# A change to a kernel

A Trainium2 kernel in Tile. Each change is traced through the code before it is run; then its result is given, and at the end why.

## The inputs

From the reference program:

~~~python
D_MODEL = 1024
BATCH = 1
SEQ = 256
DEPTH = 2
HEAD_DIM = 64
A_HEADS = 8
A_KV = 2
B_HEADS = 8
B_KV = 2
C_HEADS = 16
D_FF = 2816
GRID_W = 64
Q_BLOCK = 128
WINDOW = 128
NA_KH = 8
NA_KW = 16
ROPE_THETA = 10000.0
EPS = 1e-6
EVEN_IN = (A_HEADS + 2 * A_KV + B_HEADS + 2 * B_KV) * HEAD_DIM
EVEN_OUT = (A_HEADS + B_HEADS) * HEAD_DIM
ODD_IN = 3 * C_HEADS * HEAD_DIM
ODD_OUT = C_HEADS * HEAD_DIM
NEG_INF = -1e30
kernel_name = "hybrid_axial_window_neighbourhood_encoder"
_drawn_inputs = setup_inputs
def setup_inputs(seed: int = 0) -> dict:
    key = jax.random.key(seed)
    ks = iter(jax.random.split(key, 32))
    f32 = jnp.float32
    n_even = (DEPTH + 1) // 2
    n_odd = DEPTH // 2
    def w(shape, fan_in):
        return jax.random.normal(next(ks), shape, f32) * (fan_in ** -0.5)
    def gain(shape):
        return 1.0 + 0.1 * jax.random.normal(next(ks), shape, f32)
    return {
        "x": jax.random.normal(next(ks), (BATCH, SEQ, D_MODEL), f32),
        "ffn1_norm": gain((DEPTH, D_MODEL)),
        "ffn1_w_gate": w((DEPTH, D_MODEL, D_FF), D_MODEL),
        "ffn1_w_up": w((DEPTH, D_MODEL, D_FF), D_MODEL),
        "ffn1_w_down": w((DEPTH, D_FF, D_MODEL), D_FF),
        "mix_norm": gain((DEPTH, D_MODEL)),
        "ffn2_norm": gain((DEPTH, D_MODEL)),
        "ffn2_w_gate": w((DEPTH, D_MODEL, D_FF), D_MODEL),
        "ffn2_w_up": w((DEPTH, D_MODEL, D_FF), D_MODEL),
        "ffn2_w_down": w((DEPTH, D_FF, D_MODEL), D_FF),
        "even_w_in": w((n_even, D_MODEL, EVEN_IN), D_MODEL),
        "a_q_norm": gain((n_even, HEAD_DIM)),
        "a_k_norm": gain((n_even, HEAD_DIM)),
        "b_sink": 0.5 * jax.random.normal(next(ks), (n_even, B_HEADS), f32),
        "even_w_out": w((n_even, EVEN_OUT, D_MODEL), EVEN_OUT),
        "odd_w_qkv": w((n_odd, D_MODEL, ODD_IN), D_MODEL),
        "c_rel_bias": 0.1 * jax.random.normal(next(ks), (n_odd, C_HEADS, 2 * NA_KH - 1, 2 * NA_KW - 1), f32),
        "odd_w_out": w((n_odd, ODD_OUT, D_MODEL), ODD_OUT),
        "final_norm": gain((D_MODEL,)),
    }
def setup_inputs(seed=0):
    import zlib
    import numpy as np
    out = dict(_drawn_inputs(seed))
    spreads = {}
    factors = {'a_q_norm': 7.02, 'a_k_norm': 7.752, 'b_sink': 42.889, 'c_rel_bias': 3.317}
    for name, (base, spread) in spreads.items():
        noise = np.random.default_rng([zlib.crc32(name.encode()), seed]).standard_normal(out[name].shape)
        drawn = base * np.exp(spread * noise) if base else spread * noise
        out[name] = __import__('jax').numpy.asarray(drawn.astype(out[name].dtype))
    for name, factor in factors.items():
        out[name] = (out[name] * factor).astype(out[name].dtype)
    return out
~~~

## The kernel

This version passes the check below. Parts that the changes do not touch are left out, as marked.

~~~python
from contextlib import ExitStack
from functools import partial
import numpy as np
import concourse.bass as bass
import concourse.tile as tile
from concourse import mybir
F32 = mybir.dt.float32
F32R = mybir.dt.float32r
BF16 = mybir.dt.bfloat16
AF = mybir.ActivationFunctionType
ALU = mybir.AluOpType
AX = mybir.AxisListType
PSUM = bass.MemoryType.PSUM
P = 128
T = 256
NT = 2
D = 1024
KD = D // P
FF = 2816
HD = 64
GRID_W = 64
ROWS = T // GRID_W
EPS = 1e-6
THETA = 10000.0
NEG = -1e30
SCALE = HD ** -0.5
FF_CHUNKS = [512, 512, 512, 512, 384, 384]
DOWN = {
    0: "p0 s1 p2 s3 p4 s5 p6 s7 p8 p9 p10",
    2: "p0 s1 p2 s3 p5 p4 s7 p10 s8 p6 p9",
    3: "p0 s1 p2 s3 s5 p4 p7 p10 s8 p6 p9",
    5: "p0 s1 p2 s3 s5 p4 s7 s8 p10 p6 p9",
}
FIT = {"wp": 7, "sum": 3}
RAWS = 3
RATE = {0: 0.58, 2: 0.58, 3: 0.53, 5: 0.63}
DOWN_RATE = {0: 1.22, 2: 1.2, 3: 1.2, 5: 1.2}
ENDS = {0: [0.42, 0], 2: [0.3, 1], 3: [0.35, 0], 5: [0.4, 0]}
EVEN_RATE = [0.38, 0.48, 0.48, 0.48, 0.5]
ODD_RATE = [0.51, 0.41, 0.51, 0.49, 0.51, 0.39, 0.49, 0.51]
HELD = 2
X_WAIT = 5
R_WAIT = 7
GLU_WAIT = 5
NAT_WAIT = 2
ROPE_WAIT = [3, 3]
KB_WAIT = {
    "a": [6, 6],
    "b": [5, 7],
}
KA_WAITS = [[2, 5], [0, 5]]
QA_WAIT = [9, 9]
ROWS, ROWS_WAIT = 4, 30
BIAS_WAIT, BIAS_GAP = 4, [0, 3]
EVEN_GAP = {
    "a": [2, 2, 2, 2, 2, 2, 2, 2],
    "b": [2, 2, 2, 2, 2, 2, 3, 2],
}
ODD_GAP = [[7, 4, 4, 4, 4, 4, 4, 4], [3, 3, 5, 3, 3, 3, 5, 4]]
EVEN_WAITS = {
    "a": [[2, 3, 4, 0], [0, 3, 3, 1, 1, 1], [2, 3, 4, 0], [0, 3, 3, 1, 1, 0], [2, 3, 4, 0], [0, 3, 3, 1, 0, 0], [1, 3, 3, 0], [1, 3, 3, 1, 3, 0]],
    "b": [[1, 3, 3, 0], [0, 3, 2, 0, 0, 2], [1, 3, 2, 0], [0, 3, 0, 0, 3, 2], [2, 3, 2, 2], [0, 3, 2, 0, 0, 1], [0, 3, 2, 0], [0, 2, 2, 0, 0, 1]],
}
ODD_WAITS = [
    [[2, 4, 5, 4], [4, 5, 5, 3, 1, 2], [2, 4, 5, 4], [2, 5, 5, 5, 1, 2], [2, 4, 5, 4], [2, 6, 3, 3, 1, 2], [2, 4, 7, 4], [2, 4, 6, 3, 0, 2]],
    [[0, 2, 4, 4], [4, 3, 3, 5, 0, 3], [0, 4, 4, 4], [4, 3, 3, 6, 0, 2], [0, 4, 4, 6], [4, 2, 3, 5, 0, 2], [0, 4, 4, 4], [4, 2, 1, 5, 0, 0]],
]
WARM = 4
FILL = 2
SQ_WAIT = [10, 13]
AHEAD_START = 8
FIRST = [1, 1, 2, 2, 2]
FILLER = 128
HALF = [slice(0, HD), slice(HD, P)]
ROW = 224
BANKS = {"pj": 2, "s": 3, "o": 1, "tp": 2}
ORDERED = {
    mybir.EngineType.PE, mybir.EngineType.Activation, mybir.EngineType.DVE, mybir.EngineType.SP, mybir.EngineType.Pool
}
class Split:
    def __init__(self, raw, uses, first=False, narrow=False, kind="wp", then=None):
        self.raw, self.first, self.narrow, self.kind, self.then = raw, first, narrow, kind, then
        n = raw.shape[1]
        self.left = sum(uses[i % len(uses)] for i in range(n))
        self.parts, self.made = None, 0
    def step(self):
        return 1 if self.narrow else self.raw.shape[1]
class Piece:
    def __init__(self, split, i):
        self.split, self.i, self.w = split, i, split.raw.shape[-1]
def constants():
    f = np.float32
    def angles(pos, dim):
        inv = f(THETA) ** (-np.arange(0, dim, 2, dtype=f) / f(dim))
        a = pos.astype(f)[:, None] * inv[None, :]
        return np.cos(a), np.sin(a)
    pos = np.arange(T)
    c1, s1 = angles(pos, HD)
    cr, sr = angles(pos // GRID_W, HD // 2)
    cc, sc = angles(pos % GRID_W, HD // 2)
    ax_c = np.concatenate([cr, cr, cc, cc], 1)
    ax_s = np.concatenate([-sr, sr, -sc, sc], 1)
    ro_c = np.concatenate([c1, c1], 1)
    ro_s = np.concatenate([-s1, s1], 1)
    tab = np.stack([ax_c, ax_s, ro_c, ro_s, ro_c * f(SCALE), ro_s * f(SCALE)], 1)
    tab = tab.reshape(NT, P, 6, HD).transpose(1, 0, 2, 3).reshape(P, NT * 6 * HD)
    ident = np.eye(P, dtype=f)
    q = np.arange(P)[:, None]
    k = np.arange(P)[None, :]
    far0 = np.where(k <= q, f(0), f(NEG))
    far1 = np.where(k >= q, f(0), f(NEG))
    col = np.arange(GRID_W)
    start = np.clip(col - 8, 0, GRID_W - 16)
    inside = (col[None, :] >= start[:, None]) & (col[None, :] < start[:, None] + 16)
    near = np.where(inside, f(0), f(NEG))
    near = np.concatenate([near, near], 0)[:, ::-1]
    mats = np.concatenate([ident, near], 1)
    far = np.concatenate([far0, far1], 1)
    return {
        "c_tab": np.ascontiguousarray(tab.astype(f)),
        "c_mats": np.ascontiguousarray(mats.astype(f)),
        "c_far": np.ascontiguousarray(far.astype(f)),
    }
def pairs(stage):
    return [({"p": "plain", "s": "strassen"}[o[0]], int(o[1:])) for o in DOWN[stage].split()]
class Stage:
    def __init__(self, n):
        self.n, self.hT, self.r = n, [[], []], [None, None]
class Trunk:
    def __init__(self, ctx, tc, a, out):
        self.ctx, self.tc, self.nc, self.a, self.out = ctx, tc, tc.nc, a, out
        pool = lambda name, bufs, **kw: ctx.enter_context(tc.tile_pool(name=name, bufs=bufs, **kw))
        self.one = pool("one", 1)
        self.ph = None
        self.raw = pool("raw", RAWS)
        self.wp = pool("wp", FIT["wp"])
        self.two = pool("two", 2)
        self.acc = pool("acc", 1, space=PSUM)
        self.n = 0
        self.rate = RATE[0]
        self.tasks, self.last, self.last_v, self.late = [], [], [EPS] * NT, []
        self.units, self.whole, self.queue, self.due, self.half = self.plan(), [], [], 0, None
        self.live = {kind: 0 for kind in FIT}
    def name(self, s):
        self.n += 1
        return f"{s}_{self.n}"
    def bank(self, tag):
        return self.acc.tile([P, 512], F32, tag=tag, name=self.name(tag), bufs=BANKS[tag])
    def t(self, shape, tag, bufs=1, dtype=F32):
        return self.ph.tile(shape, dtype, tag=tag, name=self.name(tag), bufs=bufs)
    def little(self, shape, tag, bufs=1):
        return self.two.tile(shape, F32, tag=tag, name=self.name(tag), bufs=bufs)
    def phase(self, body, *args):
        with self.tc.tile_pool(name=self.name("phase"), bufs=1, reuse_waits="tile") as self.ph:
            body(*args)
    def spawn(self, gen, wait=0):
        task = [wait, gen]
        self.tasks.append(task)
        return task
    def start(self, gen):
        task = self.spawn(gen)
        self.step(task)
        return task
    def step(self, task):
        try:
            task[0] = next(task[1])
        except StopIteration:
            self.tasks.remove(task)
            task[1] = None
    def finish(self, task):
        while task[1] is not None:
            self.tick(False)
    def tick(self, supply=True):
        self.low()
        for task in list(self.tasks):
            task[0] -= 1
            if task[0] <= 0 and task[1] is not None:
                self.step(task)
        if supply:
            self.due += self.rate
            n = self.whole[0].step() if self.whole else 1
            if self.due >= n and self.room():
                self.due = min(self.due - n, n)
                self.supply()
    def room(self):
        if not self.whole:
            return False
        split = self.whole[0]
        return split.made > 0 or self.live[split.kind] < FIT[split.kind]
    def plan(self):
        a = self.a
        def columns(w2d, spans, units=None, kind="narrow"):
            w = sum(n for _, n in spans)
            k = 0
            for nk in units or (4, 4):
                pieces, o = [], 0
                for c0, n in spans:
                    src = w2d[k * P : (k + nk) * P, c0 : c0 + n].rearrange("(k p) n -> p k n", p=P)
                    pieces.append(((slice(0, P), slice(0, nk), slice(o, o + n)), src))
                    o += n
                yield pieces, nk, w, [2], kind
                k += nk
        def ffn(n, l, stage):
            c0 = 0
            for w in FF_CHUNKS:
                first = stage == 0 and c0 == 0
                yield from columns(a[n + "_w_gate"][l], [(c0, w)], FIRST if first else None, "narrow" if first else "wide")
                yield from columns(a[n + "_w_up"][l], [(c0, w)], None, "wide")
                c0 += w
            for i, (kind, pair) in enumerate(pairs(stage)):
                src = a[n + "_w_down"][l][2 * pair * P : 2 * (pair + 1) * P, :].rearrange("(k p) n -> p k n", p=P)
                uses = [2, 3 if stage == 5 and i >= len(pairs(stage)) - HELD else 2]
                yield [(slice(0, P), src)], 2, D, uses, "wide" if kind == "plain" else kind
        def even():
            w_in, w_out = a["even_w_in"][0], a["even_w_out"][0]
            for spans in ([(512, 256), (1280, 256)], [(768, 512)], [(0, 512)]):
                yield from columns(w_in, spans)
            for g in (1, 0):
                for nh in range(2):
                    pieces = []
                    for s in range(2):
                        r0 = g * 512 + s * 256
                        src = w_out[r0 : r0 + 256, nh * 512 : nh * 512 + 512].rearrange("(j p) n -> p j n", p=HD)
                        pieces.append((slice(64 * s, 64 * s + 64), src))
                    yield pieces, 4, 512, [2], "narrow"
        def odd():
            w_qkv, w_out = a["odd_w_qkv"][0], a["odd_w_out"][0]
            for g in range(2):
                for i in (1, 0, 2):
                    yield from columns(w_qkv, [(i * D + g * 512, 512)])
            for g in range(2):
                for nh in range(2):
                    src = w_out[g * 512 : g * 512 + 512, nh * 512 : nh * 512 + 512].rearrange("(j p) n -> p j n", p=P)
                    yield [(slice(0, P), src)], 4, 512, [2], "narrow"
# ... lines 235 to 240 left out
    def load(self):
# ... lines 242 to 245 left out
        if nk * w > 512:
            raw = self.raw.tile([P, nk, w], F32, tag="raw", name=self.name("raw"))
# ... lines 248 to 252 left out
        if kind == "strassen":
            self.coming(self.strassen(raw, halves))
        else:
            views = [halves(raw[:, k, :]) for k in range(nk)] if w == D else [raw[:, k : min(k + 2, nk), :] for k in range(0, nk, 2)]
            self.coming([Split(view, uses, n == 0, kind == "narrow") for n, view in enumerate(views)])
    def coming(self, splits):
        self.whole += splits
        self.queue += [Piece(split, i) for split in splits for i in range(split.raw.shape[1])]
    def strassen(self, raw, halves):
        add = lambda o, x, y: self.nc.vector.tensor_tensor(o, x, y, op=ALU.add)
        first, second = halves(raw[:, 0, :]), halves(raw[:, 1, :])
        b21, b22, b11, b12 = (t[:, i, :] for t in (first, second) for i in range(2))
        two = self.t([P, 2, 512], "two")
        flat = raw.rearrange("p k n -> p (k n)")
        def all_sums():
            add(two, second[:, 1:2, :].to_broadcast([P, 2, 512]), halves(flat[:, 512:1536]))
            add(b12, two[:, 1, :], b22)
            add(b11, b12, b21)
        return [
            Split(second[:, 0:1, :], [1], True, then=all_sums),
            Split(first, [1]),
            Split(two, [1], kind="sum"),
            Split(second, [1], kind="sum"),
        ]
    def supply(self):
        self.low()
        if not self.whole:
            return
        split = self.whole[0]
        _, a, w = split.raw.shape
        if split.parts is None:
            if split.first:
                self.load()
            if split.kind == "wp":
                split.parts = [self.wp.tile([P, 2, 512], F32R, tag=n, name=self.name(n)) for n in ("hi", "lo")]
            else:
                split.parts = [self.t([P, 2, 512], n, FIT["sum"], F32R) for n in ("shi", "slo")]
            split.parts = [t[:, :a, :w] for t in split.parts]
            self.live[split.kind] += 1
        sl = slice(split.made, split.made + split.step())
        self.high_part(split.parts[0][:, sl], split.raw[:, sl])
        split.made = sl.stop
        self.half = (split, sl)
        if split.made == a:
            self.whole.pop(0)
    def low(self, eng=None):
        if self.half is None:
            return
        split, sl = self.half
        self.half = None
        hi, lo = split.parts
        self.low_part(lo[:, sl], split.raw[:, sl], hi[:, sl], eng)
        if split.then is not None:
            split.then()
            split.then = None
    def take(self, n):
        while len(self.queue) < n:
            self.load()
        got, self.queue = self.queue[:n], self.queue[n:]
        return got
    def mm(self, ps, lh, piece, first, last, sl=slice(None), on=False):
        split = piece.split
        while split.made <= piece.i:
            self.supply()
        if self.half is not None and self.half[0] is split and self.half[1].stop > piece.i:
            self.low()
        (h, l), (wh, wl) = lh, (t[:, piece.i, sl] for t in split.parts)
        mm = partial(self.nc.tensor.matmul, skip_group_check=on)
        mm(ps, h, wh, start=first, stop=False)
        mm(ps, h, wl, start=False, stop=False)
        mm(ps, l, wh, start=False, stop=last)
        split.left -= 1
        self.live[split.kind] -= split.left == 0
        self.tick()
    def high_part(self, hi, src):
        self.nc.scalar.activation(hi, src, AF.Copy)
    def low_part(self, lo, src, hi, eng=None):
        (eng or self.nc.vector).tensor_tensor(lo, src, hi.bitcast(F32), op=ALU.subtract)
    def rstd(self, ss, n, width):
        nc = self.nc
        v = self.two.tile([P, 16], F32, tag="var", name=self.name("var"))
        nc.vector.tensor_scalar(v[:, :n], ss, 1.0 / width, EPS, op0=ALU.mult, op1=ALU.add)
        r = self.two.tile([P, 16], F32, tag=f"rstd{n}", name=self.name("rstd"), bufs=4)
        nc.gpsimd.tensor_tensor(r[:, :n], v[:, :n], self.mhalf[:, :n], op=ALU.pow)
        return r
    def row_rstd(self, tt, dest):
        nc = self.nc
        ss = self.two.tile([P, 2], F32, tag="ss", name=self.name("ss"))
        for i in range(2):
            sq = self.one.tile([P, 512], F32, tag="sq", name=self.name("sq"))
            nc.scalar.activation(sq, self.x[tt][:, i * 512 : i * 512 + 512], AF.Square, accum_out=ss[:, i : i + 1])
            yield 1
        s = self.two.tile([P, 1], F32, tag="s1", name=self.name("s1"))
        nc.vector.tensor_tensor(s, ss[:, 0:1], ss[:, 1:2], op=ALU.add)
        dest[tt] = self.rstd(s, 1, D)[:, 0:1]
    def part_h(self, tb, tt, i, k, j):
        hi = self.one.tile([P, P], F32R, tag=f"hT{tt}{k}h", name=self.name("th"))
        lo = self.one.tile([P, P], F32R, tag=f"hT{tt}{k}l", name=self.name("tl"))
        gain = self.gains[:, i * KD + k : i * KD + k + 1]
        self.nc.scalar.activation(hi, tb[:, j * P : j * P + P], AF.Copy, scale=gain)
        return hi, lo
    def part_l(self, tb, tt, i, k, j, hl):
        gain = self.gains[:, i * KD + k : i * KD + k + 1]
        self.nc.vector.scalar_tensor_tensor(
            hl[1], tb[:, j * P : j * P + P], gain, hl[0].bitcast(F32), op0=ALU.mult, op1=ALU.subtract
        )
    def prepare(self, tt, i, half, dest):
        nc = self.nc
        tb = self.bank("tp")
        for j in range(4):
            b = half * 4 + j
            nc.tensor.transpose(tb[:, j * P : (j + 1) * P], self.x[tt][:, b * P : (b + 1) * P], self.ident)
        yield 1
        his = [self.part_h(tb, tt, i, half * 4 + j, j) for j in range(4)]
        yield 1
        for j, hl in enumerate(his):
            self.part_l(tb, tt, i, half * 4 + j, j, hl)
        dest += his
    def ready(self, tt):
        while len(self.now.hT[tt]) < KD:
            self.tick(False)
        return self.now.hT[tt]
    def rstd_of(self, tt):
        while self.now.r[tt] is None:
            self.tick(False)
        return self.now.r[tt]
    def turned(self, src, n=4):
        tb = self.bank("tp")
        for i in range(n):
            self.nc.tensor.transpose(tb[:, i * P : (i + 1) * P], src[:, i * P : (i + 1) * P], self.ident)
        return tb
    def split_psum(self, tb, n, tag, dest):
        hi = self.t([P, n, P], f"{tag}h", 1, F32R)
        lo = self.t([P, n, P], f"{tag}l", 1, F32R)
        flat = lambda t: t.rearrange("p a b -> p (a b)")
        self.high_part(flat(hi), tb[:, : n * P])
        yield 1
        self.low_part(flat(lo), tb[:, : n * P], flat(hi))
        dest += [(hi[:, i, :], lo[:, i, :]) for i in range(n)]
    def stack_q(self, tb, tag, bufs, dest):
        X = [self.t([P, 4 * P], f"{tag}{s}", bufs, F32R) for s in range(2)]
        for s in range(2):
            self.high_part(X[s][HALF[s]], tb[HALF[s]])
        yield 1
        for s in range(2):
            self.low_part(X[s][HALF[1 - s]], tb[HALF[s]], X[s][HALF[s]])
        dest += [[X[s][:, b * P : b * P + P] for s in range(2)] for b in range(4)]
    def stack_k(self, tb, Z, X):
        for s in range(2):
            self.high_part(Z[s][HALF[s]], tb[HALF[s]])
        yield 1
        for s in range(2):
            self.nc.gpsimd.tensor_copy(X[s][HALF[1 - s]], Z[s][HALF[s]].bitcast(F32))
            self.low_part(X[s][HALF[s]], tb[HALF[s]], Z[s][HALF[s]])
    def keys_tiles(self, shape, name, bufs=1):
        Z, X = ([self.t(shape, f"{name}{kind}{s}", bufs, F32R) for s in range(2)] for kind in "zx")
        for s in range(2):
            self.nc.gpsimd.memset(Z[s][HALF[1 - s]].bitcast(F32), 0.0)
        return Z, X
    def project(self, hT, pieces, tag):
        ps = self.bank(tag)
        n = len(pieces)
        for k in range(n):
            self.mm(ps[:, : pieces[k].w], hT[k], pieces[k], k == 0, k == n - 1)
        return ps
    def add_to_x(self, tt, sl, ps, scale, last=True):
        nxt = self.next
        if nxt.n < 6:
            yield 1
        x = self.x[tt][:, sl.start : sl.start + ps.shape[-1]]
        self.nc.vector.scalar_tensor_tensor(x, ps, scale, x, op0=ALU.mult, op1=ALU.add)
        if last:
            self.after(tt, sl, nxt)
    def first_gates(self, W):
        nc, now = self.nc, self.now
        ps = [self.bank("s") for _ in range(NT)]
        turned = []
        def turn(j):
            banks = [self.bank("pj" if j % 2 else "tp") for _ in range(NT)]
            for tt in range(NT):
                for i in range(2):
                    k = 2 * j + i
                    nc.tensor.transpose(banks[tt][:, i * P : i * P + P], self.x[tt][:, k * P : k * P + P], self.ident)
            return banks
        def parts(j, banks):
            for i in range(2):
                self.supply()
                if i == 0 and j == 0:
                    now.hT = [[self.part_h(banks[tt], tt, 0, 0, 0)] for tt in range(NT)]
                self.low(nc.gpsimd if i == 1 else nc.vector)
            for i in range(2):
                k = 2 * j + i
                for tt in range(NT):
                    if k > 0:
                        now.hT[tt].append(self.part_h(banks[tt], tt, 0, k, i))
                    self.part_l(banks[tt], tt, 0, k, i, now.hT[tt][k])
        banks = turn(0)
        for _ in range(FILL):
            self.warm()
        parts(0, banks)
        self.due = -AHEAD_START * RATE[0]
        for tt in range(NT):
            self.spawn(self.row_rstd(tt, now.r), SQ_WAIT[tt])
        for k in range(KD):
            for tt in range(NT):
                self.mm(ps[tt], now.hT[tt][k], W[k], k == 0, k == KD - 1)
            if k % 2 == 0 and k + 2 < KD:
                parts(k // 2 + 1, turn(k // 2 + 1))
        return ps
    def ffn(self):
        nc = self.nc
        self.rate = RATE[self.now.n]
        gT = [{}, {}]
        down = pairs(self.now.n)
        tasks = []
        paired = {2 * pair: [] for kind, pair in down if kind == "strassen"}
        sums = {}
        def silu(tt, w, g, s):
            yield 1
            nc.scalar.activation(s[:, :w], g[:, :w], AF.Silu, scale=self.rstd_of(tt))
        def glu(tt, f0, w, u, s):
            yield 1
            m = self.t([P, 512], "glu", 2)
            nc.vector.scalar_tensor_tensor(m[:, :w], u[:, :w], self.now.r[tt], s[:, :w], op0=ALU.mult, op1=ALU.mult)
            yield GLU_WAIT
            n = w // P
            tb = self.turned(m, n)
            yield 1
            pairs = [f for f in range(f0, f0 + n) if f in paired and f + 1 < f0 + n]
            parts = []
            for f in pairs:
                yield from quarters(tt, f, tb, f - f0)
            if tt == 1 and f0 + n - 2 in pairs:
                n -= 1
            yield from self.split_psum(tb, n, f"g{tt}_{f0}_", parts)
            for j, part in enumerate(parts):
                gT[tt][f0 + j] = part
            for f in pairs if tt == 1 else []:
                yield from sums_of(f)
        def quarters(tt, f, tb, at):
            block = lambda i: tb[:, (at + i) * P : (at + i + 1) * P]
            if tt == 0:
                paired[f] = self.t([P, 4, P], "quarters")
                nc.scalar.activation(paired[f][:, 0:2, :].rearrange("p a b -> p (a b)"), tb[:, at * P : (at + 2) * P], AF.Copy)
                return
            q = paired[f]
            nc.scalar.activation(q[:, 2, :], block(0), AF.Copy)
            yield 1
            nc.vector.tensor_tensor(
                q[:, 3:1:-1, :], block(1).unsqueeze(1).to_broadcast([P, 2, P]), q[:, 1:3, :], op=ALU.subtract
            )
        def sums_of(f):
            k = paired[f]
            nc.vector.tensor_tensor(k[:, 1, :], k[:, 2, :], k[:, 1, :], op=ALU.subtract)
            nc.vector.tensor_tensor(k[:, 0, :], k[:, 1, :], k[:, 0, :], op=ALU.add)
            yield 1
            hi, lo = (self.t([P, 4, P], f"k{f}{p}", 1, F32R) for p in "hl")
            self.high_part(hi, k)
            yield 1
            self.low_part(lo, k, hi)
            sums[f] = [(hi[:, i, :], lo[:, i, :]) for i in (3, 2, 1, 0)]
        f0 = 0
        for ci, w in enumerate(FF_CHUNKS):
            G = self.take(KD)
            S = []
            if self.now.n + ci == 0:
                both = self.first_gates(G)
            for tt in range(NT):
                g = both[tt] if self.now.n + ci == 0 else self.project(self.ready(tt), G, "s")
                S.append(self.t([P, 512], "silu", 2))
                self.start(silu(tt, w, g, S[tt]))
            U = self.take(KD)
            for tt in range(NT):
                u = self.project(self.now.hT[tt], U, "pj")
                tasks.append(self.start(glu(tt, f0, w, u, S[tt])))
            f0 += w // P
        W = {}
        parts = [[slice(0, 512), slice(512, 1024)] for _ in range(NT)]
        if self.next.n == 6:
            self.last_gain = self.t([P, D], "last_gain")
            self.nc.sync.dma_start(self.last_gain, self.a["final_norm"].partition_broadcast(P))
            parts[1] = [slice(0, 512), slice(512, 896), slice(896, 1024)]
        Y = [[self.bank(("o", "pj")[i] if tt == 0 else "s") for i in range(2)] for tt in range(NT)]
        begun = set()
        def use(f, tt, sl, last=False, to=None):
            while f not in gT[tt]:
                self.tick(False)
            i = sl.start // 512
            at = slice(sl.start % 512, (sl.stop - 1) % 512 + 1)
            if to is not None:
                self.mm(to, gT[tt][f], W[f][i], f == held[0], last, at)
                return
            self.mm(Y[tt][i][:, at], gT[tt][f], W[f][i], (tt, i) not in begun, last, at)
            begun.add((tt, i))
        M = {}
        def seven(pair, first, last):
            b11, b21, b22, t7, t5, t8, t6 = self.take(7)
            if first:
                for task in tasks:
                    self.finish(task)
                self.rate = DOWN_RATE[self.now.n]
            f = 2 * pair
            while f not in sums:
                self.tick(False)
            def temp(name, tag, lh, piece):
                if first:
                    M[name] = self.bank(tag)
                self.mm(M[name], lh, piece, first, last)
# ... lines 561 to 568 left out
        def combine():
            op = nc.vector.scalar_tensor_tensor
            x = lambda tt, i: self.x[tt][:, i * 512 : i * 512 + 512]
            more = lambda o, y: nc.vector.tensor_tensor(o, o, y, op=ALU.add)
            yield 1
            c = self.t([P, 512], "silu", 2)
            nc.scalar.activation(c, M["1"], AF.Copy, scale=0.5)
            op(x(0, 0), M["1"], 0.5, x(0, 0), op0=ALU.mult, op1=ALU.add)
            yield 1
            v = self.t([P, 512], "silu", 2)
            op(v, M["6"], 0.5, c, op0=ALU.mult, op1=ALU.add)
            yield 1
            w = self.t([P, 512], "glu", 2)
            op(w, M["7"], -0.5, v, op0=ALU.mult, op1=ALU.add)
            yield 1
            y = self.t([P, 512], "silu", 2)
            op(y, M["5"], 0.5, v, op0=ALU.mult, op1=ALU.subtract)
            yield 1
            more(x(0, 1), y)
            z = self.t([P, 512], "glu", 2)
            yield 1
            op(z, M["5"], 0.5, w, op0=ALU.mult, op1=ALU.subtract)
            yield 1
            more(x(1, 0), w)
# ... lines 593 to 595 left out
        for i, (kind, pair) in enumerate(down[:-HELD]):
            if kind == "strassen":
                seven(pair, i == order[0], i == order[-1])
                if i == order[-1]:
                    self.start(combine())
                    self.rate, self.due = ENDS[self.now.n]
                continue
            for f in (2 * pair, 2 * pair + 1):
# ... lines 604 to 610 left out
        held = [f for _, pair in down[-HELD:] for f in (2 * pair, 2 * pair + 1)]
        for f in held:
            W[f] = self.take(2)
        for tt in range(NT):
# ... lines 615 to 619 left out
    def attend(self, qT, has_q, kT, v, has_v, tag, dest, gap, waits, norm, sink=None, bias=None, scale=None):
        nc = self.nc
        pT, sums, exs = {}, {}, {}
        def pair(tt, b0, s):
# ... lines 624 to 628 left out
            S = self.scores(tt, b0, s, qT(tt), kT, sink is not None)
            yield next(wait)
            src, m, by = self.maxima(S, tt, b0, s, sink, bias, scale)
            if e is not None:
                nc.gpsimd.tensor_tensor(e[:, s, :], sink[:, s * 4 + b0 : s * 4 + b0 + 2], m, op=ALU.add)
            yield next(wait)
            p = self.exps(src, m, by, sums[tt, b0][:, s, :])
# ... lines 636 to 647 left out
            O = self.bank("o")[:, : 2 * P]
# ... lines 649 to 651 left out
            yield next(wait)
            yield from self.split_psum(O, 2, f"{tag}{tt}{b0}", dest[tt])
        for tt in range(NT):
            for b0 in (0, 2):
                for s in range(2):
# ... lines 657 to 659 left out
                    yield gap[tt * 4 + b0 + s]
        while len(dest[NT - 1]) < 4:
            yield 1
    def weigh(self, O, b0, v, *pT):
        for i in range(2):
            for kc in range(2):
                for s in range(2):
                    self.nc.tensor.matmul(
                        O[64 * s : 64 * s + 64, i * P : i * P + P],
                        v(b0 + i, s, kc),
                        pT[s][:, i, kc, :],
                        start=(kc == 0),
                        stop=(kc == 1),
                    )
    def scores(self, tt, b0, s, qT, kT, masked):
        nc = self.nc
        S = self.bank("s").rearrange("p (h k) -> p h k", h=2)
        for i in range(2):
            q, (kz, kx) = qT[b0 + i][s], kT(b0 + i)
            nc.tensor.matmul(S[:, i, :], q, kz[s], start=True, stop=False)
            nc.tensor.matmul(S[:, i, :], q, kx[s], start=False, stop=not masked)
            if masked:
                far = 1 - tt
                nc.tensor.matmul(S[:, i, far * P : far * P + P], self.ident16, self.far[tt], start=False, stop=True)
        return S
    def maxima(self, S, tt, b0, s, sink, bias, scale):
        nc = self.nc
        m = self.little([P, 2], "m", 6)
        src, by = S, [1.0, 1.0]
        if bias is None:
            nc.vector.tensor_reduce(m, S, axis=AX.X, op=ALU.max, negate=True)
        else:
            grid = lambda t: t.rearrange("p (m k) -> p m k", k=GRID_W)
            src = self.t([P, 2, T], "p", 4)
            for i in range(2):
                nc.vector.tensor_tensor_reduce(
                    grid(src[:, i, :]), grid(S[:, i, :]), bias(tt, b0 + i, s), 1.0, NEG, ALU.add, ALU.max, m[:, i : i + 1]
                )
            mm = m
            m = self.little([P, 2], "m2", 6)
            nc.vector.tensor_scalar(m, mm, -1.0, None, op0=ALU.mult)
        if scale is not None:
            by = scale(tt, b0, s)
            mm = m
            m = self.little([P, 2], "m2", 6)
            nc.vector.tensor_tensor(m, mm, by, op=ALU.mult)
            by = [by[:, i : i + 1] for i in range(2)]
        if sink is not None:
            sk = sink[:, s * 4 + b0 : s * 4 + b0 + 2]
            mm = m
            m = self.little([P, 2], "m2", 6)
            nc.vector.scalar_tensor_tensor(m, sk, -1.0, mm, op0=ALU.mult, op1=ALU.min)
        return src, m, by
    def exps(self, src, m, by, sums):
        nc = self.nc
        p = self.t([P, 2, T], "p", 4) if src.space == PSUM else src
        for i in range(2):
            nc.scalar.activation(
                p[:, i, :], src[:, i, :], AF.Exp, bias=m[:, i : i + 1], scale=by[i], accum_out=sums[:, i : i + 1]
            )
        return p
    def normalise(self, p, sums, e, eng):
        nc = self.nc
        if e is not None:
            tot = self.little([P, 2], "tot", 6)
            nc.vector.tensor_tensor(tot, sums, e, op=ALU.add)
            sums = tot
        r = self.little([P, 2], "r", 6)
        nc.vector.reciprocal(r, sums)
        for i in range(2):
            eng.tensor_scalar(p[:, i, :], p[:, i, :], r[:, i : i + 1], 1.0, op0=ALU.mult, op1=ALU.mult)
    def transposed(self, p):
        nc = self.nc
        tb = self.bank("tp")
        for i in range(2):
            for kc in range(2):
                o = (i * 2 + kc) * P
                nc.tensor.transpose(tb[:, o : o + P], p[:, i, kc * P : kc * P + P], self.ident)
        return tb
    def rope(self, eng, dst, x, heads, axial, C, S, r=None):
# ... lines 740 to 742 left out
        def times(o, i, t):
            if r is None:
                eng.tensor_tensor(o, i, t, op=ALU.mult)
            else:
                eng.scalar_tensor_tensor(o, i, r, t, op0=ALU.mult, op1=ALU.mult)
        times(t1, x, b(C))
        for ax in range(axial):
# ... lines 750 to 754 left out
        if heads == 8:
            view = lambda t: t.rearrange("p (s j) d -> p s j d", s=2)
            for s in range(2):
                eng.tensor_tensor(dst[:, :, s, :], view(t1)[:, s], view(t2)[:, s], op=ALU.add)
        else:
            eng.tensor_tensor(dst, t1, t2, op=ALU.add)
    def squares(self, x, n, r):
        sq = self.t([P, n, HD], f"sq{n}", 2)
        flat = lambda t: t.rearrange("p a b -> p (a b)")
        self.nc.scalar.activation(flat(sq), flat(x), AF.Square, scale=r)
        return sq
    def head_rstd(self, sq, n):
        ss = self.little([P, n], f"ssq{n}", 2)
        self.nc.vector.tensor_reduce(ss, sq, axis=AX.X, op=ALU.add)
        return self.rstd(ss, n, HD)[:, :n]
    def even(self, sink):
# ... lines 771 to 782 left out
        by = [None, None]
        made = {"a": [], "b": []}
        def keys(g, tt, ps):
            yield 1
# ... lines 787 to 792 left out
            if g == "a":
                sq = self.squares(k, 2, 1.0)
                yield KA_WAITS[tt][0]
                n = self.head_rstd(sq, 2)
                nc.gpsimd.tensor_tensor(k, k, n.unsqueeze(2).to_broadcast([P, 2, HD]), op=ALU.mult)
                yield KA_WAITS[tt][1]
            self.rope(nc.gpsimd, kr, k, 2, axial[g], *tab[g][tt][2:])
            yield KB_WAIT[g][tt]
            tb = self.bank("tp")
# ... lines 802 to 805 left out
        def queries(g, tt, ps):
            yield 1
            r = self.now.r[tt]
            x = ps.rearrange("p (a b) -> p a b", a=8)
            qr = self.t([P, 4, 2, HD], "qr", 2)
            if g == "a":
                sq = self.squares(x, 8, r)
                self.rope(nc.vector, qr, x, 8, axial[g], *tab[g][tt][:2])
                yield QA_WAIT[tt]
                n = self.head_rstd(sq, 8)
                by[tt] = self.little([P, 8], f"by{tt}")
                nc.gpsimd.tensor_scalar(by[tt], n, r, 1.0, op0=ALU.mult, op1=ALU.mult)
            else:
                self.rope(nc.vector, qr, x, 8, axial[g], *tab[g][tt][:2], r)
                yield ROPE_WAIT[tt]
            tb = self.turned(qr.rearrange("p j s d -> p (j s d)"))
            yield 1
            yield from self.stack_q(tb, f"qT{g}{tt}", 1, qT[g][tt])
        def heads(g):
            return self.attend(
                lambda tt: qT[g][tt],
                lambda tt, b0: len(made[g]) > 2 + tt and all(task[1] is None for task in made[g][: 3 + tt]),
                lambda b: kT[g],
                lambda b, s, kc: vv[g][kc][:, s * HD : s * HD + HD],
# ... lines 830 to 833 left out
                EVEN_WAITS[g],
                nc.gpsimd,
                sink=sink if g == "b" else None,
                scale=(lambda tt, b, s: by[tt][:, s * 4 + b : s * 4 + b + 2]) if g == "a" else None,
            )
        def both():
            yield from heads("b")
            yield from heads("a")
        self.rate = next(rates)
        W = self.take(KD)
        for tt in range(NT):
            ps = self.project(self.ready(tt), W, "s")
            for g in "ba":
                made[g].append(self.start(keys(g, tt, ps)))
        attention = None
        for g in "ba":
            self.rate = next(rates)
            W = self.take(KD)
            for tt in range(NT):
                ps = self.project(self.now.hT[tt], W, "pj")
                made[g].append(self.start(queries(g, tt, ps)))
                if attention is None:
                    attention = self.start(both())
        self.out_proj([oT["b"], oT["a"]], attention, rates)
    def out_proj(self, oT, attention, rates):
        for g in range(2):
            self.rate = next(rates)
            W = self.take(8)
# ... lines 862 to 873 left out
    def fetch_row(self, rel, n):
        row = self.little([P, 2, ROW], "rows", ROWS)
        for j in range(2):
            off = 2 * n * 465 + (5 - j) * 31 - 48
            src = bass.AP(rel.tensor, rel.offset + off, [[1, 64], [465, 2], [1, 5 * 31 + 64]])
            self.nc.sync.dma_start(row[64 * j : 64 * j + 64, :, 0 : 5 * 31 + 64], src)
        self.rows.append(row)
    def first_rows(self, rel):
        for n in range(ROWS):
            yield ROWS_WAIT
            self.fetch_row(rel, n)
    def bias_tables(self, rel, tables, read):
        nc = self.nc
        yield BIAS_WAIT
        for n in range(8):
# ... lines 889 to 891 left out
            for i in range(2):
                row = self.rows[n][:, i, :]
                runs = bass.AP(row.tensor, row.offset, [row.ap[0], [31, 6], [1, GRID_W]])
                near = self.near.unsqueeze(1).to_broadcast([P, 6, GRID_W])
                nc.gpsimd.tensor_tensor(bias[:, i], runs, near, op=ALU.add)
                if i == 0:
                    yield BIAS_GAP[n // 4]
# ... lines 899 to 902 left out
    def odd(self, rel):
        nc = self.nc
        rates = iter(ODD_RATE)
        oT, made, groups = [[[], []], [[], []]], [[], []], []
        rs = [None, None]
        tables, read = [], [0] * 8
        self.start(self.bias_tables(rel, tables, read))
        def bias(g, tt, b, s):
            read[4 * g + b] += 1
            return tables[4 * g + b][:, s, 2 - 2 * tt : 6 - 2 * tt, ::-1]
        def natural(i, tt, ps, dst):
            yield 1
            r = self.rstd_of(tt)
            if i == 0 and rs[tt] is None:
                rs[tt] = self.little([P, 1], f"rs{tt}")
                nc.vector.tensor_scalar(rs[tt], r, SCALE, None, op0=ALU.mult)
            nat = self.t([P, 512], "nat", 2)
            nc.scalar.activation(nat, ps, AF.Copy, scale=rs[tt] if i == 0 else r)
# ... lines 921 to 929 left out
        def values(tt, ps, vv):
            yield 1
            v = self.t([P, 512], f"ov{tt}", 2)
            nc.scalar.activation(v, ps, AF.Copy, scale=self.now.r[tt])
            vv.append(v)
        def heads(g, qT, kT, vv):
            return self.attend(
                lambda tt: qT[tt],
                lambda tt, b0: (
                    len(made[g]) > 2 + tt
                    and all(task[1] is None for task in made[g][: 3 + tt])
                    and len(tables) > 4 * g + b0 + 1
                ),
# ... lines 943 to 948 left out
                ODD_WAITS[g],
                nc.vector,
                bias=lambda *at: bias(g, *at),
            )
        def both():
            yield from groups[0]
            while len(groups) == 1:
                yield 1
            yield from groups[1]
        for g in range(2):
# ... lines 959 to 961 left out
            for i in (1, 0, 2):
                self.rate = next(rates)
                W = self.take(KD)
                for tt in range(NT):
# ... lines 966 to 969 left out
                    dst = qT[tt] if i == 0 else kT
                    made[g].append(self.start(natural(i, tt, ps, dst)))
                if i == 0:
                    groups.append(heads(g, qT, kT, vv))
# ... lines 974 to 976 left out
    def after(self, tt, sl, nxt):
        nc = self.nc
        if nxt.n < 6:
            half = sl.start // 512
            self.spawn(self.prepare(tt, nxt.n, half, nxt.hT[tt]), X_WAIT)
            if half == 1:
                self.spawn(self.row_rstd(tt, nxt.r), R_WAIT)
            return
        x, w, done = self.x[tt][:, sl], sl.stop - sl.start, sl.stop == D
        sq = self.t([P, 512], "sq")
        v = self.two.tile([P, 1], F32, tag="last_v", name=self.name("v"), bufs=4)
        if tt == 1 and sl.start == 0:
            nc.scalar.activation(sq, x, AF.Square, scale=D ** -0.5, accum_out=v)
            self.last_v[tt] = v
        else:
            if tt == 1 and not done:
                nc.vector.tensor_scalar(self.last_v[tt], self.last_v[tt], EPS, None, op0=ALU.add)
            nc.vector.tensor_tensor_reduce(sq[:, :w], x, x, 1.0 / D, self.last_v[tt], ALU.mult, ALU.add, v)
            self.last_v[tt] = v
        if done:
            r = self.two.tile([P, 1], F32, tag="last_r", name=self.name("r"))
            nc.gpsimd.tensor_tensor(r, v, self.mhalf[:, 0:1], op=ALU.pow)
        if sl.start and not done:
            self.late.append(sl)
            return
        if not done:
            nc.gpsimd.tensor_tensor(self.last[tt][:, sl], x, self.last_gain[:, sl], op=ALU.mult)
            return
        for part in (*self.late, sl):
            y = self.last[tt][:, part]
            nc.vector.tensor_tensor(y, self.x[tt][:, part], self.last_gain[:, part], op=ALU.mult)
        self.late = []
        out = self.out.rearrange("b s d -> (b s) d")[tt * P : tt * P + P, :]
        own, other = slice(0, 704), slice(704, D)
        nc.scalar.activation(self.last[tt][:, other], self.last[tt][:, other], AF.Copy, scale=r)
        nc.vector.tensor_scalar(self.last[tt][:, own], self.last[tt][:, own], r, None, op0=ALU.mult)
        for queue, part in ((nc.sync, own), (nc.scalar, other)):
            queue.dma_start(out[:, part], self.last[tt][:, part])
    def next_stage(self):
        self.now, self.next = self.next, Stage(self.next.n + 1)
    def tables(self):
        nc = self.nc
        yield 30
        self.tab = self.even_pool.tile([P, NT, 6, HD], F32, tag="tab", name="tab")
        nc.sync.dma_start(self.tab, self.a["c_tab"].rearrange("p (t i d) -> p t i d", t=NT, i=6))
        m16 = self.even_pool.tile([P, 4 * P], BF16, tag="m16", name="m16")
        nc.gpsimd.tensor_copy(m16[:, 0:P], self.ident)
        far = self.even_pool.tile([P, 2 * P], F32, tag="far", name="far")
        nc.sync.dma_start(far, self.a["c_far"])
        nc.gpsimd.tensor_copy(m16[:, P : 3 * P], far)
        self.ident16 = m16[:, 0:P]
        self.far = [m16[:, P : 2 * P], m16[:, 2 * P : 3 * P]]
        self.sink = self.little([P, 8], "sink")
        nc.sync.dma_start(self.sink, self.a["b_sink"][0].partition_broadcast(P))
        gq = self.even_pool.tile([P, 2, HD], F32, tag="gq", name="gq")
        nc.sync.dma_start(gq[:, 0, :], self.a["a_q_norm"][0].partition_broadcast(P))
        nc.sync.dma_start(gq[:, 1, :], self.a["a_k_norm"][0].partition_broadcast(P))
        self.gtab = self.even_pool.tile([P, NT, 4, HD], F32, tag="gtab", name="gtab")
        nc.gpsimd.tensor_scalar(gq[:, 0, :], gq[:, 0, :], SCALE, 1.0, op0=ALU.mult, op1=ALU.mult)
        for tt in range(NT):
            for i in range(2):
                nc.gpsimd.tensor_tensor(self.gtab[:, tt, 2 * i, :], self.tab[:, tt, 0, :], gq[:, i, :], op=ALU.mult)
                for o in range(0, HD, 16):
                    n = o + 16 if o % 32 == 0 else o - 16
                    nc.gpsimd.tensor_tensor(
                        self.gtab[:, tt, 2 * i + 1, o : o + 16],
                        self.tab[:, tt, 1, o : o + 16],
                        gq[:, i, n : n + 16],
                        op=ALU.mult,
                    )
    def run(self):
        nc, a, one = self.nc, self.a, self.one
        zeros = one.tile([P, 512], F32, tag="sq", name="zeros")
        nc.vector.memset(zeros, 0.0)
        zero16 = zeros.bitcast(BF16)[:, 0:512]
        self.warm = lambda: nc.tensor.matmul(self.bank("o"), zero16[:, :P], zero16, start=True, stop=True)
        for _ in range(WARM):
            self.warm()
        self.mhalf = self.little([P, FILLER], "mhalf")
        nc.gpsimd.memset(self.mhalf, -0.5)
        mats = self.mats = one.tile([P, 2 * P], F32, tag="mats", name="mats")
        self.ident = mats[:, 0:P]
        self.near = mats[:, P : P + GRID_W]
        self.gains = mats[:, P + GRID_W : P + GRID_W + 6 * KD]
        self.x = [one.tile([P, D], F32, tag=f"x{tt}", name=f"x{tt}") for tt in range(NT)]
        xin = a["x"].rearrange("b s d -> (b s) d")
        def load_x(queue, c0, c1):
            for tt in range(NT):
                queue.dma_start(self.x[tt][:, c0:c1], xin[tt * P : tt * P + P, c0:c1])
# ... lines 1066 to 1080 left out
        with self.tc.tile_pool(name="tables", bufs=1, reuse_waits="tile") as self.even_pool:
# ... lines 1082 to 1094 left out
_INS = [
# ... lines 1096 to 1099 left out
def kernel(**inputs):
# ... lines 1101 to 1109 left out
    for n, v in {**given, **fixed}.items():
        arrays[f"in_{n}"] = v
        args[n] = nc.dram_tensor(f"in_{n}", v.shape, mybir.dt.from_np(v.dtype), kind="ExternalInput").ap()
    out = nc.dram_tensor("out_0", (1, T, D), F32, kind="ExternalOutput").ap()
    with tile.TileContext(nc, schedule_with_timeline_sim=True) as tc, ExitStack() as ctx:
        ctx.enter_context(tc.manual_schedule(engines=ORDERED))
        Trunk(ctx, tc, args, out).run()
# ... lines 1117 to 1119 left out
~~~

## The check

Each version is built for the chip and then run in the instruction-level simulator with its race detector on. The run must end, and the outputs must be finite and agree with the reference within bounds. A version can fail by a data race, a semaphore race, a deadlock, NaN or inf, wrong values, a read of memory that it has not written, or a refusal by the build. The simulator fills memory that was never written with NaN and refuses most reads of bytes that still belong to an earlier tile. Tile gives a tile its slot at its first write; tiles of one tag take their slots in the order in which the code first writes them, while other ready work may be reordered; a deadlock over slots is found when the kernel is built.

## Change 1, to the kernel above

~~~diff
--- before.py
+++ after.py
@@ -67,10 +67,11 @@
 ]
 WARM = 4
 FILL = 2
-SQ_WAIT = [10, 13]
-AHEAD_START = 8
+SQ_WAIT = [5, 8]
+SQ_GAP = 4
+AHEAD_START = 9
 FIRST = [1, 1, 2, 2, 2]
-FILLER = 128
+FILLER = 80
 HALF = [slice(0, HD), slice(HD, P)]
 ROW = 224
 BANKS = {"pj": 2, "s": 3, "o": 1, "tp": 2}
@@ -345,6 +346,17 @@
         s = self.two.tile([P, 1], F32, tag="s1", name=self.name("s1"))
         nc.vector.tensor_tensor(s, ss[:, 0:1], ss[:, 1:2], op=ALU.add)
         dest[tt] = self.rstd(s, 1, D)[:, 0:1]
+    def first_rstd(self, tt, dest):
+        v = EPS
+        for i in range(2):
+            sq = self.one.tile([P, 512], F32, tag="sq", name=self.name("sq"))
+            x = self.x[tt][:, i * 512 : i * 512 + 512]
+            old, v = v, self.two.tile([P, 1], F32, tag="first_v", name=self.name("v"), bufs=4)
+            self.nc.vector.tensor_tensor_reduce(sq, x, x, 1.0 / D, old, ALU.mult, ALU.add, v)
+            yield SQ_GAP
+        r = self.two.tile([P, 1], F32, tag="first_r", name=self.name("r"))
+        self.nc.gpsimd.tensor_tensor(r, v, self.mhalf[:, 0:1], op=ALU.pow)
+        dest[tt] = r
     def part_h(self, tb, tt, i, k, j):
         hi = self.one.tile([P, P], F32R, tag=f"hT{tt}{k}h", name=self.name("th"))
         lo = self.one.tile([P, P], F32R, tag=f"hT{tt}{k}l", name=self.name("tl"))
@@ -436,7 +448,8 @@
             return banks
         def parts(j, banks):
             for i in range(2):
-                self.supply()
+                if W[2 * j + i].split.made <= W[2 * j + i].i:
+                    self.supply()
                 if i == 0 and j == 0:
                     now.hT = [[self.part_h(banks[tt], tt, 0, 0, 0)] for tt in range(NT)]
                 self.low(nc.gpsimd if i == 1 else nc.vector)
@@ -452,7 +465,7 @@
         parts(0, banks)
         self.due = -AHEAD_START * RATE[0]
         for tt in range(NT):
-            self.spawn(self.row_rstd(tt, now.r), SQ_WAIT[tt])
+            self.spawn(self.first_rstd(tt, now.r), SQ_WAIT[tt])
         for k in range(KD):
             for tt in range(NT):
                 self.mm(ps[tt], now.hT[tt][k], W[k], k == 0, k == KD - 1)
~~~

### Trace

1. The hunks in order.
- Constants: `SQ_WAIT` becomes [5, 8], `SQ_GAP = 4` is new, `AHEAD_START` goes from 8 to 9, and `FILLER` from 128 to 80. The last sets the width of the `mhalf` tile in pool `two`.
- New `first_rstd`: tag `sq` (pool `one`, one slot), new tags `first_v` (`bufs=4`) and `first_r` (pool default 2), `tensor_tensor_reduce` on VectorE, `pow` on GpSimd, result into `dest[tt]`.
- `parts`: `self.supply()` now runs only if the piece is not yet made. This touches `whole`, `half`, `due` and the `hi`/`lo` slots of `wp`.
- `first_gates`: the spawned generator is `first_rstd` instead of `row_rstd`.

2. `FILLER`. The printed uses of `mhalf` are `self.mhalf[:, :n]` in `rstd`, with n of 1 (`row_rstd`), 2 or 8 (`head_rstd`), and `self.mhalf[:, 0:1]`. The memset covers the whole 80 columns, so every read is of written bytes. Other uses of `FILLER` could lie only in left-out lines.

3. Space. `mhalf` shrinks from 128 × 4 = 512 bytes to 80 × 4 = 320 bytes per partition, which frees 192. Each [P, 1] tile takes a padded 32 bytes: `first_v` needs 4 × 32 = 128 and `first_r` needs 2 × 32 = 64, together 192. The balance is exactly zero. The `row_rstd` tags (`ss`, `s1`, `var`, `rstd1`) stay in use through `after`, so they neither vanish nor grow. The smaller filler pays for the new tags.

4. Timing of `first_rstd`. The tasks are spawned after `parts(0, banks)`. Each `mm` ticks once, and 8 k × 2 tt gives 16 ticks. For tt 0, wait 5: first half at tick 5 (k=2, tt=0), `yield 4`, second half at tick 9, `yield 4`, `pow` at tick 13. For tt 1: ticks 8, 12 and 16. `dest[1]` is therefore set on the very last tick of `first_gates`. Does a consumer run sooner? `silu` is started after `first_gates` returns, and it yields 1 before `self.rstd_of(tt)`. Its first real step comes in a tick of the `U` projection, when both `now.r` entries are set. This matters, because a wait in `rstd_of` would tick from inside a running generator and could step that generator again. Tick 16 arrives just in time, so the inner loop never turns. `glu` reads `self.now.r[tt]` later still.

5. Is the new arithmetic right? `v` starts as the float `EPS`. The first reduce gives EPS + Σx²/D over 512 columns, and the second starts from `old`, the first tile, and adds the other 512. `pow` with -0.5 gives (mean + EPS)^-0.5, which is what `rstd` forms from `1.0 / width, EPS`. The argument order matches the call in `after`: `tensor_tensor_reduce(sq[:, :w], x, x, 1.0 / D, self.last_v[tt], ALU.mult, ALU.add, v)`, where `last_v` also begins as the float EPS. `old, v = v, self.two.tile(...)` evaluates its right side first, so `old` is the previous value, and the two generators keep separate locals.

6. Operands. `x` appears twice as an SBUF input from partition 0, and the scalar, `sq` and `v` also start at partition 0. The different-quadrant condition the Trainium skill gives for VectorE is not met. GpSimd reads only SBUF (`v`, `mhalf`), so its ban on PSUM is respected. `dest[tt] = r` is a [P, 1] tile rather than a slice; `after` passes such tiles as `scale=r` and as a `tensor_scalar` operand.

7. Dependence between the two reduces of one row. The Trainium skill warns that VectorE's drain does not make a same-engine read of a [P, 1] statistic safe. Here `old` is a Tile tile written by the earlier reduce as `v`, so Tile records that read-after-write and sets the wait. `v` into the GpSimd `pow`, and `r` into ScalarE and VectorE, are tracked in the same way.

8. Slots of the small tags. `first_v` is first written in the order tt0 half 0 (tick 5), tt1 half 0 (8), tt0 half 1 (9), tt1 half 1 (12): four tiles in four slots, with no reuse. `first_r` holds two tiles in two slots, live until the last `glu` of stage 0, and nothing asks for a third.

9. Tag `sq` has one slot, which `zeros` holds first. Could a warm matmul read it after tick 5 takes the slot? The printed calls of `self.warm()` are the `WARM` loop in `run` and the `FILL` loop ahead of `parts(0, banks)`, both traced before the spawn. The first reduce waits for those TensorE reads, which wait on nothing from it. The interleaved `sq` tiles are written by VectorE only and never read, so each releases on its own write and the next follows on the same queue. The later ScalarE `sq` writes of `row_rstd` wait for the release of the fourth.

10. Moved reads of `x`. At tick 9 the reduce reads columns 512 to 1023 of tt 0, while `turn(3)`, which transposes columns 768 to 1023, is traced after tick 10. Formerly the second half was read at tick 11, after `turn(3)`, so this read is now earlier. Its DMA must be traced before it. `load_x` is a local of `run`, defined before the phases; its call lines are left out. Columns 512 to 767 are already needed by `turn(2)` after tick 6. Nothing printed defers the last block to between those two places, and once traced the DMA write is a tracked dependency. VectorE may then stand at the reduce until the data lands, but a load of `x` needs no VectorE result.

11. The guard in `parts`. `FIRST = [1, 1, 2, 2, 2]` gives narrow splits with steps of one k, so pieces 0 to 7 have `i` = 0, 0, 0, 1, 0, 1, 0, 1. In `parts(0)` piece 0 has `made` 0 <= 0, so it is supplied; so is piece 1. `parts(1)` supplies 2 and 3 (`made` 0, then 1), and `parts(3)` supplies 6 and 7. With `due = -9 × 0.58 = -5.22`, `due` reaches -5.22 + 10 × 0.58 = 0.58 at tick 10 and 1.16 at tick 11. A tick's supply thus first fires after `parts(3)`, and the guard is true on all eight trips.

12. If the guard were ever false, is a low part lost? `self.half` would still be set by the earlier supply, and `self.low(...)` in `parts`, or the `half` test in `mm`, writes it before the matmul. With `half` at None, `low` returns. In `tick`, `room()` limits `live["wp"]` to 7: the gate occupies five splits, and splits 0 and 1 have freed theirs by tick 4, since `left` is 2 for each.

13. PSUM. The removed `row_rstd` and the new code both use SBUF alone, and the banks `s`, `pj` and `tp` are taken in the same order. No bank gains a reader.

14. Weighing. The riskiest new access is the reduce at ticks 5 to 12 into the `sq` slot that held `zeros`. It is closed by both `self.warm()` loops being traced before `self.spawn(self.first_rstd(tt, now.r), SQ_WAIT[tt])`. The tightest count is `dest[1]` at tick 16 of 16, closed by `silu` being started only after `first_gates` returns. Space balances at 192 bytes each way. No fault was met; what remains is the left-out lines around `load_x` and `load`. The forecast is a pass.

Verdict before the run: it passes the check (chance of passing: 91 in 100).

### Result

The version passed the check. It also gave the right result on a Trainium2 chip.

## Why change 1 passed

A near version deadlocked:

~~~text
DeadlockException: Deadlock detected!
Tile raw_35_164 (needed by I-165, InstDMACopy from kernel.py::252) is waiting for a slot of tag 'raw' of pool 'raw' (bufs=3); all of that tag's slots are held by raw_12_110, raw_19_124, raw_26_136.
Tile v_64_246 (needed by I-247, InstCustomDveAnt from kernel.py::355) is waiting for a slot of tag 'first_v' of pool 'two' (bufs=2); all of that tag's slots are held by v_47_198, v_62_240.
If the tiles on a line above must be live at the same time, raise bufs= for their tag or give some of them another tag.
  line 1127, in kernel: with tile.TileContext(nc, schedule_with_timeline_sim=True) as tc, ExitStack() as ctx:
~~~

From that version to this one:

~~~diff
--- before.py
+++ after.py
@@ -72,5 +72,5 @@
 AHEAD_START = 9
 FIRST = [1, 1, 2, 2, 2]
-FILLER = 128
+FILLER = 80
 HALF = [slice(0, HD), slice(HD, P)]
 ROW = 224
@@ -352,5 +352,5 @@
             sq = self.one.tile([P, 512], F32, tag="sq", name=self.name("sq"))
             x = self.x[tt][:, i * 512 : i * 512 + 512]
-            old, v = v, self.two.tile([P, 1], F32, tag="first_v", name=self.name("v"))
+            old, v = v, self.two.tile([P, 1], F32, tag="first_v", name=self.name("v"), bufs=4)
             self.nc.vector.tensor_tensor_reduce(sq, x, x, 1.0 / D, old, ALU.mult, ALU.add, v)
             yield SQ_GAP
~~~

The place most easily broken is the slot count of `first_v`. The two `first_rstd` generators interleave: by the printed waits the first writes fall at tick 5 (row tile 0, half 0), 8 (row tile 1, half 0), 9 (row tile 0, half 1) and 12 (row tile 1, half 1). Each second reduce writes a new `v` and reads the previous one as `old`. At tick 9 both first-half tiles are still awaited by a reader, so a third slot is needed, and `bufs=4` gives every tile its own.

The near version left `first_v` at two slots. Its message names the pair: `v_64_246`, needed by I-247, waits while `v_47_198` and `v_62_240` hold both. By the write order `v_47` is the `old` of that same reduce, so it cannot be released until I-247 has run. `v_62` is held for the other row tile's second reduce, which comes later in VectorE's order. Neither slot can free first.

The `raw` line is likely a consequence: VectorE stands at I-247, and low parts behind it, which read the older `raw` tiles, cannot run.

The deciding rule comes from the message and the code: a tag needs as many slots as it has tiles live at once, and an instruction's output cannot take the slot of its own input.

The trace in hindsight. The forecast was right. Step 8 decided it: its write order (5, 8, 9, 12) and "four tiles in four slots, with no reuse" fit the message, in which the third tile waits on the first two. It did not work out that two slots would deadlock, and step 14 ranked the `sq` slot as the riskiest access instead.

Step 1 is false in listing "`due`" among what the guarded `supply` touches: its printed lines change `whole`, `half` and `live`, while `due` is changed in `tick`.

Step 10 rested on the left-out `load_x` calls. The simulator pass shows that this order builds and reads written bytes, and the separate chip run gave the right result. Step 2 left uses of `FILLER` in unseen lines open; the pass settles that for this version.

To carry over. When interleaved generators chain a running value through fresh tiles of one tag, count the tiles live at the first second-round write, including the previous value that this instruction itself reads, and compare that with the tag's `bufs`.
